# A change to a kernel

A Trainium2 kernel in raw Bass. Each change is traced through the code before it is run; then its result is given, and at the end why.

## The inputs

From the reference program:

~~~python
D_MODEL = 1024
BATCH = 1
SEQ = 512
DEPTH = 1
D_FF = 2816
A_WIDTH = 512
A_GROUPS = 8
A_GROUP_DIM = A_WIDTH // A_GROUPS
CHUNK = 128
B_HEADS = 8
B_QK_DIM = 64
B_V_DIM = 2 * B_QK_DIM
B_WIDTH = B_HEADS * B_V_DIM
ROPE_THETA = 500000.0
ROT_DIM = B_QK_DIM // 4
Q_BLOCK = 128
NORM_EPS = 1e-6
LN_EPS = 1e-5
COL_SIZES = (D_MODEL, D_MODEL, 2 * A_WIDTH,
             B_HEADS * 2 * B_QK_DIM, B_HEADS * 2 * B_QK_DIM, B_WIDTH)
IN_COLS = sum(COL_SIZES)
COL_SPLITS = tuple(int(c) for c in np.cumsum(COL_SIZES)[:-1])
_first_inputs = first_inputs
_narrow_inputs = first_inputs
D_SSM = 512
SSM_GROUP = 16
N_SSM_GROUPS = D_SSM // SSM_GROUP
SSM_STATE = 64
D_ATTN = D_MODEL - D_SSM
HEAD_DIM = 64
N_Q_HEADS = D_ATTN // HEAD_DIM
N_KV_HEADS = 2
Q_PER_KV = N_Q_HEADS // N_KV_HEADS
KV_DIM = N_KV_HEADS * HEAD_DIM
D_IN = D_SSM + D_ATTN + 2 * KV_DIM
WINDOW = 128
BLOCK = 128
N_BUCKETS = 32
MAX_DISTANCE = 128
CONV_WIDTH = 3
N_MOD = 6
EPS = 1e-6
NEG_INF = -1e30
def setup_inputs(seed=0):
    out = dict(first_inputs(seed))
    for name, value in second_inputs(seed + 1).items():
        if name != "x":
            out[name + "_2"] = value
    return out
def setup_inputs(seed=0):
    import zlib
    import numpy as np
    out = dict(_drawn_inputs(seed))
    spreads = {}
    factors = {'a_ln_gain': 4.415,
     'a_ln_bias': 4.485,
     'b_lambda_q1': 53.12,
     'norm1_w_2': 4.799,
     'lam_re_2': 64.0,
     'lam_im_2': 38.496,
     'log_dt_2': 45.56,
     'ssm_b_re_2': 48.976,
     'ssm_b_im_2': 52.64,
     'ssm_c_re_2': 53.52,
     'ssm_c_im_2': 51.296,
     'b_glu_2': 8.0,
     'q_norm_w_2': 8.0,
     'k_norm_w_2': 8.0,
     'sinks_2': 189.535,
     'out_norm_ssm_2': 6.604,
     'out_norm_attn_2': 6.439,
     'norm2_w_2': 4.353,
     'conv_b_2': 8.0}
    for name, (base, spread) in spreads.items():
        noise = np.random.default_rng([zlib.crc32(name.encode()), seed]).standard_normal(out[name].shape)
        drawn = base * np.exp(spread * noise) if base else spread * noise
        out[name] = jnp.asarray(drawn.astype(out[name].dtype))
    for name, factor in factors.items():
        out[name] = (out[name] * factor).astype(out[name].dtype)
    return out
~~~

## The kernel

This version passes the check below. Parts that the changes do not touch are left out, as marked.

~~~python
import itertools
import math
from contextlib import ExitStack
import numpy as np
import concourse.bass as bass
from concourse import mybir
F32 = mybir.dt.float32
F32R = mybir.dt.float32r
BF16 = mybir.dt.bfloat16
I32 = mybir.dt.int32
ALU = mybir.AluOpType
ACT = mybir.ActivationFunctionType
AX = mybir.AxisListType
P = 128
T = 512
TB = T // P
D = 1024
KD = D // P
FF = 2816
KF = FF // P
A_W = 512
A_G = 8
HEADS = 8
QK = 64
ROT = 8
# ... lines 26 to 28 left out
NS = 16
SG = 16
# ... lines 31 to 35 left out
PANEL = 2048
# ... lines 37 to 89 left out
        self.engine, self.semaphore, self.n = engine, semaphore, 0
# ... lines 91 to 94 left out
def build(nc, inp, rel_onehot, out):
# ... lines 96 to 103 left out
    with ExitStack() as ctx:
        def sb(name, shape, dt=F32, scope=ctx):
            return scope.enter_context(nc.sbuf_tensor(name, shape, dt))
        sems = {}
        def S(name):
            if name not in sems:
                sems[name] = ctx.enter_context(nc.semaphore(name))
            return sems[name]
        B = [ctx.enter_context(nc.psum_tensor(f"bank{i}", [P, T], F32)) for i in range(8)]
        ident = sb("ident", [P, P])
        ones = sb("ones", [P, P])
# ... lines 115 to 117 left out
        small = sb("small", [P, 96])
        stat = sb("stat", [P, 96])
# ... lines 120 to 125 left out
        gain1 = sb("gain1", [P, 2 * KD])
# ... lines 127 to 135 left out
        w_raw = [sb(f"w_raw{i}", [P, PANEL]) for i in range(2)]
        w_hi = [sb(f"w_hi{i}", [P, PANEL], F32R) for i in range(2)]
        w_lo = [sb(f"w_lo{i}", [P, PANEL], F32R) for i in range(2)]
        tmp = sb("tmp", [P, 6, T])
# ... lines 140 to 158 left out
        h_hi, h_lo, tz, ca_out = overlay(
# ... lines 160 to 227 left out
        def sum_bank(name):
            return B[5 if name == "ps" else 7]
# ... lines 230 to 244 left out
        NORM_PARTS = {"n1": (KD, KD), "nm": (KD, 2), "n2": (KD, 2), "p1": (KD, 2), "pa": (4, 4), "ps": (4, 4), "p2": (KD, 2)}
        NORMS = list(NORM_PARTS)
        LATE = ("n1", "nm", "n2")
        NORM, NORM_SQ, NORM_SUM, NORM_H, NORM_ROOT = {}, {}, {}, {}, {}
# ... lines 249 to 261 left out
        def wait_x(eng, stage, k, c=1):
            name, first = X_OF[stage]
            tiles = IN_HALVES.get(stage, 0)
            eng.wait_ge(S(name), first + k + (tiles * c if k >= KD - tiles else 0))
# ... lines 266 to 334 left out
        def _(sp):
            def load(n, source, k, c):
# ... lines 337 to 342 left out
                sp.dma_start(panel(w_raw, i, k, c), source).then_inc(S(f"w_landed{i % 2}"), 16)
# ... lines 344 to 387 left out
            for q in range(D // PC):
                sp.dma_start(x_in[:, :, q * PC:(q + 1) * PC], x_v[:, :, q * PC:(q + 1) * PC]).then_inc(S(f"x_landed{q}"), 16)
# ... lines 390 to 417 left out
            for b in range(TB):
                for half in range(2):
                    sp.wait_ge(S(f"out_turned{half}"), b + 1)
                sp.dma_start(out_v[:, b, :], x_in[:, b, :]).then_inc(S("out_stored"), 16)
            sp.wait_ge(S("out_stored"), 16 * TB)
        @block.gpsimd
        def _(pool):
            done = Steps(pool, S("pool_done"))
            done(pool.memset(ones[:], 1.0))
            done(pool.memset(ident[:], 0.0))
            done(pool.memset(causal[:], 0.0))
            done(pool.affine_select(out=ident[:], in_=ident[:], compare_op=ALU.not_equal, fill=1.0, base=0,
# ... lines 430 to 434 left out
            for i, source in enumerate((ident, causal)):
# ... lines 436 to 442 left out
            def beside(name, between, after_first, behind=None):
                first = MOD_AT[name]
                groups = sum(end - start for start, end, mods, _ in PHASES[name] if mods)
                group(0, first, range(MOD_SLOTS))
                between()
                group(0, first, range(MOD_SLOTS, KD))
                after_first()
                with pool.Fori(1, groups) as i:
# ... lines 451 to 461 stand in the diff
            flat = tz_dram.rearrange("h s t c -> (h s t c)").rearrange("(p c) -> p c", p=P)
            copies = P // BESIDE_STEPS
            def tables(i):
                pool.dma_start(flat[:, bass.ds(i * ZEROS, ZEROS)], zero[:]).then_inc(S("zero_stored"), 16)
                pool.dma_start(band_dram.ap()[:, bass.ds(i * copies, copies), :],
                               band[:].unsqueeze(1).to_broadcast([NQ, copies, BAND])).then_inc(S("band_stored"), 16)
            beside("ffn1", cleared, lambda: tables(0), tables)
            def norm(name, before):
                tiles, direct = NORM_PARTS[name]
                for k in range(tiles - direct):
                    wait_x(pool, before, k)
                    done(pool.tensor_tensor(tmp[:, min(k, 1), :], x[:, k, :], x[:, k, :], ALU.mult))
                    if k:
                        ins = pool.tensor_tensor(tmp[:, 0, :], tmp[:, 0, :], tmp[:, 1, :], ALU.add)
                        if k < tiles - direct - 1:
                            done(ins)
                ins.then_inc(S("norm_added"), 1)
            norm("nm", "ffn1")
# ... lines 480 to 489 left out
            norm("n2", "mixer")
# ... lines 491 to 519 left out
            norm("p1", "ffn2")
# ... lines 521 to 523 left out
            norm("p2", "mix2")
        @block.scalar
        def _(act):
            done = Steps(act, S("act_done"))
            def split(n, i=None):
                if i is None:
                    if n >= END:
                        return
                    i = n
                    act.wait_ge(S(f"w_landed{i % 2}"), 16 * (n // 2 + 1))
                    if n >= 2:
                        act.wait_ge(S("pe_done"), used(n - 2))
                else:
                    act.wait_ge(S(f"w_landed{i % 2}"), (n - (i % 2)) * 8 + 16)
                    act.wait_ge(S("pe_done"), (n - 2) * 4 + 4)
                act.copy(w_hi[i % 2][:], w_raw[i % 2][:]).then_inc(S("w_hi_done"), 1)
            def norm_squares(name, tiles, ready, between={}):
                count, direct = NORM_PARTS[name]
                for d in range(direct):
# ... lines 543 to 545 left out
                    if d >= 2:
                        act.wait_ge(S("norm_summed"), NORM_SUM[name] + d - 1)
                    act.activation(tmp[:, 2 + d % 2, :], tiles[:, count - direct + d, :], ACT.Square).then_inc(S("norm_sq"), 1)
            def norm_root(name, width=D):
                act.wait_ge(S("norm_summed"), sums_of(name))
                act.activation(rstd[:], sum_bank(name)[:], ACT.Abs_reciprocal_sqrt, scale=1.0 / width, bias=eps_col).then_inc(S("norm_root"), 1)
            def norm_cast(name, hi=h_hi, shift=None, ks=None):
                for k in range(NORM_PARTS[name][0]) if ks is None else ks:
                    act.wait_ge(S("norm_h"), NORM_H[name] + k + 1)
                    source = tmp[:, 2 + k % 4, :]
                    if shift is None:
                        act.copy(hi[:, k, :], source).then_inc(S("norm_hi"), 1)
                    else:
                        act.activation(hi[:, k, :], source, ACT.Identity, bias=shift(k)).then_inc(S("norm_hi"), 1)
            def half_square(before, k, halves):
                wait_x(act, before, k, halves[-1])
                at = slice(HALF[halves[0]].start, HALF[halves[-1]].stop)
                act.activation(tmp[:, 2 + k % 2, at], x[:, k, at], ACT.Square).then_inc(S("norm_sq"), 1)
            def half_root(name, c):
                act.wait_ge(S("norm_summed"), NORM_SUM[name] + HALF_SUMS * (c + 1))
                act.activation(rstd[:, HALF[c]], half_sum(name, c), ACT.Abs_reciprocal_sqrt, scale=1.0 / D, bias=eps_col).then_inc(S("norm_root"), 1)
            def half_cast(name, shift, items):
                for s in items:
                    k, c = ITEMS[name][s]
                    act.wait_ge(S("norm_h"), NORM_H[name] + s + 1)
                    act.activation(h_hi[:, k, HALF[c]], slot(s), ACT.Identity, bias=shift(k)).then_inc(S("norm_hi"), 1)
            def scaled_hi(name, before, gain, ks):
                for k in ks:
                    wait_x(act, before, k)
                    act.activation(h_hi[:, k, :], x[:, k, :], ACT.Identity, scale=gain(k)).then_inc(S("norm_hi"), 1)
            def turned_angles(angles, sines):
                act.activation(sines, angles, ACT.Sin, scale=-TWO_PI).then_inc(S("rot_made"), 1)
                done(act.activation(angles, angles, ACT.Abs))
                act.activation(angles, angles, ACT.Sin, scale=-TWO_PI, bias=half_pi_col).then_inc(S("rot_made"), 1)
# ... lines 580 to 587 left out
            def stored(i, r):
# ... lines 589 to 591 left out
                act.copy(wb_out[:, r], B[(4, 7)[r]][:].rearrange("p (s w c) -> p s w c", s=2, w=2)).then_inc(S("wb_turned"), 1)
# ... lines 593 to 604 left out
            def swiglu(name):
                base = BASE[name]
                for start, stop, _, extra in PHASES[name]:
# ... lines 608 to 618 left out
                    with act.Fori(start, stop) as i:
                        split(i * 2 + (base + 2), base)
                        for t in range(2):
                            act.wait_ge(S("gate_scaled"), i * 2 + (HID[name] + t + 3))
                            act.activation(tmp[:, t, :], tmp[:, t, :], ACT.Silu).then_inc(S("silu"), 1)
                        split(i * 2 + (base + 3), base + 1)
                        for t in range(2):
                            act.wait_ge(S("hid"), i * 2 + (HID[name] + t + 3))
                            act.copy(hid_hi[:, bass.ds(i * 2 + t, 1), :], tmp[:, 2 + t:3 + t, :]).then_inc(S("hid_hi"), 1)
# ... lines 628 to 635 left out
                    if c in beside:
                        beside[c]()
            act.sem_inc(S("silu"), 2)
            for i, name in enumerate(("ffn1_norm", "c_2")):
                act.dma_start(gain_row[KD * i:KD * i + KD], inp[name].rearrange("o (k p) -> (o k) p", p=P)).then_inc(S("gain_landed"), 16)
            for name in EARLY_ROWS:
# ... lines 642 to 651 stand in the diff
                act.wait_ge(S("angles"), 1)
                for angle, sine, cosine in ((s5[:, 4, :], s5[:, 6, :], s5[:, 7, :]), (ang[:, 0], sin_t[:], cos_t[:])):
                    act.activation(sine, angle, ACT.Sin).then_inc(S("sines"), 1)
                    done(act.activation(cosine, angle, ACT.Abs))
                    act.activation(cosine, cosine, ACT.Sin, scale=-1.0, bias=half_pi_col).then_inc(S("sines"), 1)
            swiglu("ffn1")
# ... lines 658 to 680 left out
            def v_gm_out(b):
                act.wait_ge(S("gmlp_columns"), 1)
                act.activation(vg[:, b, :], v_gm_bank(b)[:], ACT.Gelu, scale=token_roots[:, b:b + 1]).then_inc(S("v_gm_out"), 1)
# ... lines 684 to 689 left out
            act.activation(stat[:, 40:44], stat[:, 36:40], ACT.Sqrt, bias=ln_eps_col).then_inc(S("ln_root"), 1)
            def turned(j):
                dst = (qT, kT)[j // 2]
                for f in range(4):
                    act.wait_ge(S("qk_t"), 4 * j + f + 1)
                    act.copy(dst[:, 4 * (j % 2) + f, :], B[4 + f][:]).then_inc(S("qk_t_out"), 1)
            def queries_keys(j):
# ... lines 697 to 699 left out
                tokens(f"qk{j}", lambda b: act.activation(raw[:, b, :], B[b][:], ACT.Identity, scale=token_roots[:, b:b + 1]).then_inc(S("qk_out"), 1))
                if j == 2:
                    for f in range(4):
                        act.wait_ge(S("ya_h"), 2 * f + 2)
                        act.copy(ya_hi[:, f, :], tmp[:, 4 + f % 2, :]).then_inc(S("ya_hi_out"), 1)
# ... lines 705 to 707 left out
                act.activation(tmp[:, 0:4, :], raw[:], ACT.Square).then_inc(S("qk_sq"), 1)
                act.wait_ge(S("qk_ssq"), j + 1)
                act.activation(stat[:, 0:32], stat[:, 0:32], ACT.Sqrt, scale=1.0 / QK, bias=eps_col).then_inc(S("qk_root"), 1)
            def values(g):
                def moved(b):
                    act.activation(vtok[:, b, g * T:(g + 1) * T], B[b][:], ACT.Identity, scale=token_roots[:, b:b + 1]).then_inc(S("v_out"), 1)
# ... lines 714 to 717 left out
            for f in range(2):
                act.wait_ge(S("ws_t"), f + 1)
                act.copy(wsT[:, 4 * f:4 * f + 4, :], B[6 + f][:].rearrange("p (g t) -> p g t", g=4)).then_inc(S("ws_t_out"), 1)
# ... lines 721 to 739 left out
            def soft(u):
# ... lines 741 to 743 left out
                for m in range(2):
                    bank = 2 * (u % 2) + m
# ... lines 746 to 748 left out
                    act.activation(tmp[:, 2 * s + m, :keys], B[bank][:, :keys], ACT.Exp, bias=stat[:, bank:bank + 1],
                                   accum_out=stat[:, 6 + 2 * s + m:7 + 2 * s + m]).then_inc(S("at_exp"), 1)
            def a_turned(u):
# ... lines 752 to 755 left out
                act.copy(aT[:, u % 2, :keys], B[6][:, :keys]).then_inc(S("at_t_out"), 1)
            def o_out(u):
# ... lines 758 to 760 left out
                act.activation(o_sq[:], o_of(h)[:, i, :], ACT.Square,
                               accum_out=stat[:, 16 + i * HEADS + h:17 + i * HEADS + h]).then_inc(S("at_o"), 1)
# ... lines 763 to 774 left out
            act.activation(stat[:, 16:48], stat[:, 16:48], ACT.Sqrt, scale=1.0 / P, bias=eps_col).then_inc(S("at_root"), 1)
            beside(len(UNITS))
            for h in range(HEADS):
                act.wait_ge(S("yb_h"), h + 1)
                act.copy(yb_hi[:, h, :], tmp[:, h % 4, :]).then_inc(S("yb_hi_out"), 1)
# ... lines 780 to 788 left out
            def m_hi_out(t):
                act.wait_ge(S("m_h"), t + 1)
                act.copy(m_hi[:, t, :], tmp[:, t % 4, :]).then_inc(S("m_hi_out"), 1)
# ... lines 792 to 813 left out
            for b in range(TB):
                act.wait_ge(S("pe_done"), used(n + 1, b + 1))
                act.copy(q2_raw[:, b, :], B[b][:]).then_inc(S("q2_out"), 1)
                act.activation(q_sq[:, b, :], B[b][:], ACT.Square).then_inc(S("q2_out"), 1)
            act.wait_ge(S("qk2_ssq"), 1)
            act.activation(stat[:, 0:32], stat[:, 0:32], ACT.Sqrt, scale=1.0 / QK, bias=eps_col).then_inc(S("qk2_root"), 1)
            split(n + 3)
            for b in range(TB):
                act.wait_ge(S("pe_done"), used(n + 2, b + 1))
                act.copy(k2_raw[:, b, :], B[b][:, 0:NKV * QK]).then_inc(S("kv2_out"), 1)
                act.copy(v2[:, b], B[b][:, NKV * QK:2 * NKV * QK].rearrange("p (n d) -> p n d", n=NKV)).then_inc(S("kv2_out"), 1)
            act.wait_ge(S("kv2_out"), 2 * TB)
            act.activation(k_sq[:], k2_raw[:], ACT.Square).then_inc(S("k2_sq"), 1)
            split(n + 4)
            act.wait_ge(S("qk2_ssq"), 2)
            act.activation(stat[:, 32:40], stat[:, 32:40], ACT.Sqrt, scale=1.0 / QK, bias=eps_col).then_inc(S("qk2_root"), 1)
            for f in range(6):
                act.wait_ge(S("qk2_t"), f + 1)
                if f < 4:
                    act.copy(q2T[:, f, :], B[f][:]).then_inc(S("qk2_t_out"), 1)
                else:
                    act.copy(k2T[:, f - 4, :], B[f - 2][:]).then_inc(S("qk2_t_out"), 1)
# ... lines 836 to 841 left out
            def u_moved(q):
                act.wait_ge(S("u_t"), q + 1)
                act.copy(uc[:, QUAD * q:QUAD * q + QUAD].rearrange("p s t c -> p (s t c)"), u_bank(q)[:]).then_inc(S("u_moved"), 1)
# ... lines 845 to 848 left out
            def sw_exp(u):
# ... lines 850 to 852 left out
                for h in range(4):
                    p = prob[:, u % 2, h, lo:]
                    act.activation(p, p, ACT.Exp, bias=sw_cols(48, u)[:, h:h + 1], accum_out=sw_cols(56, u)[:, h:h + 1]).then_inc(S("sw_exp"), 1)
                act.activation(sw_cols(64, u), sw_cols(64, u), ACT.Exp).then_inc(S("sw_exp"), 1)
            def sw_turned(u):
                if u >= 2:
                    act.wait_ge(S("sw_pv"), u - 1)
                for i, kb in enumerate(SW_BLOCKS[u]):
                    act.wait_ge(S("sw_t"), SW_BEFORE[u] + i + 1)
                    act.copy(pT[:, u % 2, kb, :], B[2 * (u % 2) + kb][:]).then_inc(S("sw_t_out"), 1)
            def sw_out(u):
                b, n = SW_UNITS[u]
                act.wait_ge(S("sw_pv"), u + 1)
                act.copy(yat[:, 2 * n:2 * n + 2, b * P:(b + 1) * P], B[7][:, 0:2 * P].rearrange("p (j q) -> p j q", j=2)).then_inc(S("sw_out"), 1)
            def s5_gelu(tiles):
# ... lines 868 to 871 left out
                for t in tiles:
                    act.wait_ge(S("z_out"), t + 1)
                    act.copy(z_hi[:, t, :], ys[:, t, :]).then_inc(S("z_hi_out"), 1)
# ... lines 875 to 921 left out
            for k in range(4):
                act.activation(yat_sq[:, k, :], yat[:, k, :], ACT.Square).then_inc(S("yat_squared"), 1)
# ... lines 924 to 929 left out
            for k in range(4):
                act.wait_ge(S("glu_out"), k + 1)
                act.activation(ys_sq[:, k, :], ys[:, k, :], ACT.Square).then_inc(S("ys_squared"), 1)
# ... lines 933 to 950 left out
            for part in range(2):
                at = slice(part * PANEL // 2, (part + 1) * PANEL // 2)
                ins = act.copy(w_hi[n % 2][:, at], w_raw[n % 2][:, at])
                if part:
                    ins.then_inc(S("w_hi_done"), 1)
# ... lines 956 to 958 left out
            with act.Fori(0, GU_STEPS) as i:
                for half in range(2):
                    split(i * 2 + (base + 2 + half), base + half)
                    for t in range(2):
                        act.wait_ge(S("pe_done"), i * 8 + (4 * base + 4 * half + 2 * t + 2))
                        act.wait_ge(S("hid"), i * 2 + (HID["ffn3"] + t + 1))
                        act.activation(tmp[:, 2 * half + t, :], B[2 * half + t][:], ACT.Identity,
                                       scale=col_at("conv_w_2:2", i * 2, KF * half + t),
                                       bias=col_at("conv_b_2", i * 2, KF * half + t)).then_inc(S("ffn3_own"), 1)
                for t in range(2):
                    act.wait_ge(S("ffn3_conv"), i * 8 + (2 * t + 14))
                    act.activation(tmp[:, 2 + t, :], tmp[:, 2 + t, :], ACT.Silu).then_inc(S("silu"), 1)
                for t in range(2):
                    act.wait_ge(S("hid"), i * 2 + (HID["ffn3"] + t + 3))
                    act.copy(hid_hi[:, bass.ds(i * 2 + t, 1), :], tmp[:, 4 + t:5 + t, :]).then_inc(S("hid_hi"), 1)
            down("ffn3")
            for b in range(TB):
                act.wait_ge(S("out_t"), 2 * b + 2)
                act.copy(x_in[:, b, T:D], B[(2 * b + 1) % 4][:]).then_inc(S("out_turned1"), 1)
        @block.vector
        def _(dve):
            done = Steps(dve, S("dve_done"))
            def split(n, i=None):
                if i is None:
                    if n >= END:
                        return
                    i = n
                dve.wait_ge(S("w_hi_done"), n + 1)
                if not isinstance(n, int) or n:
                    dve.wait_ge(S("w_split"), n)
                s = i % 2
                dve.tensor_tensor(w_lo[s][:], w_raw[s][:], w_hi[s][:].bitcast(F32), ALU.subtract).then_inc(S("w_split"), 1)
# ... lines 991 to 1002 left out
            def scaled_lo(name, gain, ks):
                for k in ks:
                    dve.wait_ge(S("norm_hi"), NORM[name] + k + 1)
                    dve.scalar_tensor_tensor(h_lo[:, k, :], x[:, k, :], gain(k), h_hi[:, k, :].bitcast(F32), ALU.mult, ALU.subtract)                        .then_inc(S("norm_split"), 1)
            def norm(name, tiles, gain, shift=None, hi=None, lo=None, width=D, panel=None, between={}):
                hi, lo = (h_hi, h_lo) if hi is None else (hi, lo)
                count, at = NORM_PARTS[name][0], NORM[name]
                refined_root(name, width)
                for k in range(count + 1):
                    if k in between:
                        between[k]()
                    if k < count:
                        if k >= 4:
                            dve.wait_ge(S("norm_split"), at + k - 3)
                        dve.scalar_tensor_tensor(tmp[:, 2 + k % 4, :], tiles[:, k, :], gain(k), rstd[:],
                                                 ALU.mult, ALU.mult).then_inc(S("norm_h"), 1)
                    if k == 5 and panel is not None:
                        split(panel)
                    if k:
                        dve.wait_ge(S("norm_hi"), at + k)
                        h, hi_k = tmp[:, 2 + (k - 1) % 4, :], hi[:, k - 1, :].bitcast(F32)
                        if shift is None:
                            ins = dve.tensor_tensor(lo[:, k - 1, :], h, hi_k, ALU.subtract)
                        else:
                            ins = dve.scalar_tensor_tensor(lo[:, k - 1, :], h, shift(k - 1), hi_k, ALU.add, ALU.subtract)
                        ins.then_inc(S("norm_split"), 1)
# ... lines 1029 to 1040 left out
            def half_lo(name, shift, s):
                k, c = ITEMS[name][s]
                dve.wait_ge(S("norm_hi"), NORM[name] + s + 1)
                dve.scalar_tensor_tensor(h_lo[:, k, HALF[c]], slot(s), shift(k), h_hi[:, k, HALF[c]].bitcast(F32), ALU.add, ALU.subtract).then_inc(S("norm_split"), 1)
# ... lines 1045 to 1058 left out
            def s5_matrices():
                dve.wait_ge(S("rot_t_made"), 1)
                dve.wait_ge(S("s5_landed"), 320)
                shape = [P, NS, SG]
# ... lines 1063 to 1101 left out
            def prepared(i, r):
# ... lines 1103 to 1108 left out
                for n, d, table, source, dst in ((0, NPOW, pw, cc, ca), (6, CHUNK, pw_back, bb, wb_in)):
                    shape = [P, 2, d, SG]
# ... lines 1111 to 1249 left out
            dve.memset(small[:, 22:23], LN_EPS).then_inc(S("cols_made"), 1)
# ... lines 1251 to 1254 left out
            dve.tensor_copy(gain1[:], B[6][:, 0:2 * KD]).then_inc(S("x_turned"), 1)
            for k in range(KD):
                dve.wait_ge(S("x_t"), k + 2)
                dve.tensor_copy(x[:, k, :], B[2 + k % 4][:]).then_inc(S("x_turned"), 1)
# ... lines 1259 to 1290 left out
            neg_lam = small[:, 12:13]
            def lambda_exponents():
                dve.wait_ge(S("spread_landed"), 16 * 13)
                for i in range(2):
                    done(dve.tensor_tensor(lam_in[:, 2 * i, :], lam_in[:, 2 * i, :], lam_in[:, 2 * i + 1, :], ALU.mult))
                    done(dve.tensor_reduce(small[:, 8 + i:9 + i], lam_in[:, 2 * i, :], AX.X, ALU.add))
                for i in (0, 2):
                    done(dve.tensor_scalar(gains[:, i, :], gains[:, i, :], QK**-0.5, None, ALU.mult))
            def lambda_value():
                exp(small[:, 10:12], small[:, 8:10], 2)
                done(dve.tensor_tensor(neg_lam, small[:, 11:12], small[:, 10:11], ALU.subtract))
# ... lines 1302 to 1322 left out
            def rotary_angles():
                posf = stat[:, 0:TB]
# ... lines 1325 to 1339 left out
            def s5_factors():
                done(dve.tensor_tensor(f_re, a_re, lr, ALU.mult))
                done(dve.tensor_tensor(t2, a_im, li, ALU.mult))
                done(dve.tensor_tensor(f_re, f_re, t2, ALU.add))
                done(dve.tensor_tensor(f_re, f_re, tv, ALU.mult))
                done(dve.tensor_tensor(f_im, a_im, lr, ALU.mult))
# ... lines 1346 to 1352 stand in the diff
            split(BASE["mixer"] + 1)
            refined_root("nm")
            def part_splits(name):
                n, panels, _ = PART[name]
                for i in range(panels):
                    split(n + i + 2)
            def spread(ap, shape):
                return ap.unsqueeze(2).to_broadcast(shape)
# ... lines 1361 to 1369 left out
            dve.tensor_copy(stat[:, 36:40], tmp[:, 5, 1:2 * TB:2]).then_inc(S("gmlp_columns"), 1)
# ... lines 1371 to 1377 left out
            done(dve.reciprocal(stat[:, 40:44], stat[:, 40:44]))
            dve.wait_ge(S("gmlp_landed"), 64)
            for b in range(TB):
                done(dve.tensor_scalar(vg[:, b, :], vg[:, b, :], tmp[:, 5, 2 * b:2 * b + 1], stat[:, 40 + b:41 + b],
# ... lines 1382 to 1384 left out
            def heads(j, between=None):
# ... lines 1386 to 1388 left out
                dve.tensor_reduce(stat[:, 0:n], tmp[:, 0:4, :].rearrange("p b (h d) -> p (b h) d", d=QK), AX.X, ALU.add).then_inc(S("qk_ssq"), 1)
                dve.wait_ge(S("qk_root"), j + 1)
                done(dve.reciprocal(stat[:, 0:n], stat[:, 0:n]))
                done(dve.tensor_tensor(raw, raw, spread(stat[:, 0:n], [P, n, QK]), ALU.mult))
                done(dve.tensor_tensor(raw, raw, gains[:, j // 2:j // 2 + 1, :].to_broadcast([P, n, QK]), ALU.mult))
                if between is not None:
# ... lines 1395 to 1397 left out
                shape = [P, TB, HEADS, ROT]
                cos_b, sin_b = (a[:].unsqueeze(2).to_broadcast(shape) for a in (cos_t, sin_t))
# ... lines 1400 to 1447 left out
            def row_max(u):
                keys = (UNITS[u][1] + 1) * P
                for m in range(2):
                    bank = 2 * (u % 2) + m
# ... lines 1452 to 1482 left out
            def scale(h):
# ... lines 1484 to 1596 left out
            dve.tensor_reduce(stat[:, 32:40], k_sq[:].rearrange("p b (h d) -> p (b h) d", d=QK), AX.X, ALU.add).then_inc(S("qk2_ssq"), 1)
# ... lines 1598 to 1708 left out
            for b in range(TB):
                dve.wait_ge(S("out_t"), 2 * b + 1)
                dve.tensor_copy(x_in[:, b, 0:T], B[2 * b % 4][:]).then_inc(S("out_turned0"), 1)
        @block.tensor
        def _(pe):
            def products(out_ap, terms, first=True, last=True):
                for i, (stationary, moving) in enumerate(terms):
                    mm = pe.matmul(out_ap, stationary, moving, start=first and i == 0, stop=last and i == len(terms) - 1)
                return mm
            def feature_terms(n, k, c, at, hi, lo, wait=None, k0=0):
                wh, wl = panel(w_hi, n, k, c), panel(w_lo, n, k, c)
# ... lines 1720 to 1729 left out
            def token_terms(n, k, c, b, hi, lo, k0=0, own=block_of):
                wh, wl = panel(w_hi, n, k, c), panel(w_lo, n, k, c)
# ... lines 1732 to 1735 left out
            def stream(out_ap, terms, total, first=True, last=True):
                for i, (stationary, moving) in enumerate(terms):
                    mm = pe.matmul(out_ap, stationary, moving, start=first and i == 0, stop=last and i == total - 1)
                return mm
            def norm(name, only=None):
                tiles, direct = NORM_PARTS[name]
                if direct < tiles:
# ... lines 1743 to 1752 stand in the diff
                        pe.wait_ge(S("ys_squared"), d + 1)
                        square = ys_sq[:, d, :]
                    else:
                        pe.wait_ge(S("norm_sq"), NORM_SQ[name] + d + 1)
                        square = tmp[:, 2 + d % 2, :]
                    pe.matmul(sum_bank(name)[:], ones[:], square, start=direct == tiles and d == 0,
                              stop=d == direct - 1).then_inc(S("norm_summed"), 1)
            def half_sums(name, c, squares):
                bank = half_sum(name, c)
                pe.wait_ge(S("norm_added"), ADDED.index(name) + 1)
                pe.matmul(bank, ones[:], tmp[:, 0, HALF[c]], start=True, stop=False).then_inc(S("norm_summed"), 1)
                for k, n in zip((6, 7), squares):
                    pe.wait_ge(S("norm_sq"), NORM_SQ[name] + n)
                    pe.matmul(bank, ones[:], tmp[:, 2 + k % 2, HALF[c]], start=False, stop=k == 7).then_inc(S("norm_summed"), 1)
            def ready_item(name, k, c, low):
                pe.wait_ge(S("norm_split" if low else "norm_hi"), NORM[name] + ITEMS[name].index((k, c)) + 1)
            def half_terms(n, k, c, at, half, hi, lo, k0=0):
                wh, wl = panel(w_hi, n, k, c), panel(w_lo, n, k, c)
# ... lines 1771 to 1776 left out
            def ready_hi(name):
                return lambda k: pe.wait_ge(S("norm_hi"), NORM[name] + k + 1)
            def by_k(n, banks, hi, lo, wait=None, ks=range(KD), first=0, last=KD - 1, wait_hi=None):
                wh, wl = panel(w_hi, n, KD, PC), panel(w_lo, n, KD, PC)
                for k in ks:
                    if wait_hi:
                        wait_hi(k)
                    for part, terms in enumerate((((wh, hi), (wl, hi)), ((wh, lo),))):
                        if wait and part == (1 if wait_hi else 0):
                            wait(k)
                        for t, bank in enumerate(banks):
                            at = slice(t * P, (t + 1) * P)
                            for i, (w, h) in enumerate(terms):
                                mm = pe.matmul(bank[:], w[:, k, at], h[:, k, :], start=k == first and part == 0 and i == 0,
                                               stop=k == last and part == 1)
                            if k == last and part == 1:
# ... lines 1793 to 1802 stand in the diff
                pe.wait_ge(S("w_split"), n + 1)
                for k in range(KD):
                    for t, bank in enumerate(banks):
                        mm = pe.matmul(bank[:], wl[:, k, t * P:(t + 1) * P], h_hi[:, k, :], start=False, stop=k == KD - 1)
                        if k == KD - 1:
                            mm.then_inc(S("pe_done"), 2)
            def gate_up(name, h_name, free, sums=None):
                base = BASE[name]
                for start, stop, mods, extra in PHASES.get(name, ((1, GU_STEPS, False, None),)):
                    with pe.Fori(start, stop) as i:
                        for half in range(2):
                            if sums and start == 0 and half == 0:
                                first_gate(base, [B[0], B[1]], h_name, sums)
# ... lines 1816 to 1818 left out
                            by_k(base + half, [B[2 * half], B[2 * half + 1]], h_hi, h_lo)
                        if mods:
                            pe.wait_ge(S("mod_step"), i * MOD_STEPS + ((MOD_AT[name] + 1) * MOD_STEPS + MOD_SLOTS))
                            for part in (mod_hi, mod_lo):
                                mm = pe.matmul(B[6][0:8, :], row_of[:], part[:],
                                               start=start == 0 and part is mod_hi, stop=stop == MOD_STOP[name] and part is mod_lo)
# ... lines 1825 to 1828 left out
                    if name in PHASES and stop == GU_STEPS:
                        pe.wait_ge(S("rows_made"), 2 * list(PHASES).index(name) + 2)
                        for s4 in range(4):
                            mm = pe.transpose(B[5][:, 8 * s4:8 * s4 + 8], tmp[0:8, 4, s4 * P:(s4 + 1) * P], ident[0:8, 0:8])
                        mm.then_inc(S("rows_t"), 1)
                    if name == "ffn2" and extra == 0:
                        pe.wait_ge(S("s5_landed"), 320)
                        for part in range(2):
                            for c in range(4):
                                mm = pe.transpose(B[4 + part][:, c * P:(c + 1) * P], c_in[:, part, c].rearrange("p w n -> p (w n)"), ident[:])
                            mm.then_inc(S("c_t"), 1)
            def chunk_pair(i, r):
# ... lines 1841 to 1843 left out
                for s in range(2):
                    for part in range(2):
                        at = (2 * s + part) * P
                        pe.transpose(B[(4, 7)[r]][:, at:at + P], wb_in[:, r, s, part, :], ident[:])
# ... lines 1848 to 1858 left out
            def down(name):
# ... lines 1860 to 1862 left out
                for first, end in ((0, 1), (1, 2)) if name == "ffn2" else ((0, 2), ):
                    with pe.Fori(first, end) as j:
                        for c in range(8):
# ... lines 1866 to 1878 left out
                                        half_sums("p1", 0, (1, 2))
                                continue
                            for t in range(2):
                                terms = feature_terms(base + c, kn, PC, t * P, hid_hi, hid_lo, None, k0)
                                mm = stream(down_bank(name, c // 4 * 2 + t)[:], terms, 3 * kn, c % 4 == 0, c % 4 == 3 or (first == 1 and c == 6))
                                if c % 4 == 3:
                                    mm.then_inc(S("pe_done"), 2)
                            if c % 4 < 3:
                                mm.then_inc(S("pe_done"), 4)
            def idle_products(count, moving):
                for _ in range(count):
                    pe.matmul(B[4][:, 0:moving.shape[1]], ones[:], moving, start=True, stop=True)
            pe.sem_inc(S("mod_acc_free"), 1)
            pe.wait_ge(S("pool_done"), 1)
            idle_products(8, ones[:])
            pe.wait_ge(S("pool_done"), 5)
            pe.wait_ge(S("gain_landed"), 32)
            pe.transpose(B[6][:, 0:2 * KD], gain_row[:], ident[0:2 * KD, 0:2 * KD]).then_inc(S("x_t"), 1)
            for k in range(KD):
                if k >= 4:
                    pe.wait_ge(S("x_turned"), k - 2)
                pe.wait_ge(S(f"x_landed{k * P // PC}"), 16)
# ... lines 1901 to 1907 stand in the diff
                for tile in range(3):
                    n = ROW_COUNTS[tile]
                    pe.transpose(B[4][:, tile * P:tile * P + n], rows[0:n, tile, :], ident[0:n, 0:n]).then_inc(S("rows_t"), 1)
# ... lines 1911 to 1917 stand in the diff
                return free
            gate_up("ffn1", "n1", swiglu_free("ffn1"), first_sums)
            down("ffn1")
            def tokens(name, before, first=None, own=block_of, between=None, inside=None, bank=lambda b: B[b]):
                n = PART[name][0]
                for half in range(2):
                    pe.wait_ge(S("w_split"), n + half + 1)
                    wh, wl = panel(w_hi, n + half, 4, T), panel(w_lo, n + half, 4, T)
                    if first and half == 0:
                        for k in range(4):
                            for wait, terms in ((ready_hi, ((h_hi, wh), (h_hi, wl))), (ready, ((h_lo, wh),))):
                                wait(first)(k)
                                for b in range(TB):
                                    for i, (h, w) in enumerate(terms):
                                        mm = pe.matmul(bank(b)[:], own(h[:, k], b), w[:, k, :], start=k == 0 and wait is ready_hi and i == 0,
# ... lines 1933 to 1937 left out
                    for b in range(TB):
# ... lines 1939 to 1942 left out
                        mm = stream(bank(b)[:], token_terms(n + half, 4, T, b, h_hi, h_lo, 4 * half, own), 12, half == 0, half == 1)
# ... lines 1944 to 1949 left out
            def features(name, evac, before, hi, lo, wait=None, start=0, bank=bank_of, end=None):
                n, panels, outs = PART[name]
                for t in range(start, end or outs):
# ... lines 1953 to 1957 left out
                    elif before:
                        pe.wait_ge(S(before[0]), before[1] - 3 + t)
                    k, c = (4, T) if outs // panels == 4 else (KD, PC)
                    stream(bank(t)[:], feature_terms(n + i, k, c, per * P, hi, lo, wait if t == start else None), 3 * k)\
                        .then_inc(S("pe_done"), 4 // (outs // panels))
            def turn(j):
                pe.wait_ge(S("qk_done"), j + 1)
                for f in range(4):
                    if j:
                        pe.wait_ge(S("qk_t_out"), 4 * (j - 1) + f + 1)
                    elif f >= 2:
# ... lines 1969 to 1971 left out
                    for b in range(TB):
                        mm = pe.transpose(B[4 + f][:, b * P:(b + 1) * P], qk_raw[j % 2][:, b, f * P:(f + 1) * P], ident[:])
                    mm.then_inc(S("qk_t"), 1)
            def turned_roots():
                pe.wait_ge(S("rows_made"), 3)
                for b in range(TB):
                    mm = pe.transpose(B[7][:, b * P:(b + 1) * P], rstd[:, b * P:(b + 1) * P], ident[:])
                mm.then_inc(S("rows_t"), 1)
            wait_x(pe, "ffn1", 5)
            tokens("v_gm", None, "nm", between=lambda: norm("nm"), inside=turned_roots, bank=v_gm_bank)
# ... lines 1982 to 2111 left out
            pe.wait_ge(S("w_hi_done"), n + 2)
# ... lines 2113 to 2125 left out
            for b in range(TB):
                pe.wait_ge(S("q2_out"), 2 * b + 2)
                stream(B[b][:, 0:PC], token_terms(n, KD, PC, b, h_hi, h_lo), 3 * KD).then_inc(S("pe_done"), 1)
# ... lines 2129 to 2331 left out
            for c in range(2):
                stream(tile7_bank(c)[:, HALF[c]], half_terms(n + 3, KD, PC, P, c, h_hi, h_lo), 3 * KD).then_inc(S("pe_done"), 1)
                if c == 0:
                    half_sums("p2", 0, (1, 2))
            def first_step():
# ... lines 2337 to 2347 left out
                def up(k, c):
                    wh = panel(w_hi, n + 1, KD, PC)
                    if (k, c) == (0, 0):
                        pe.wait_ge(S("w_hi_done"), n + 2)
# ... lines 2352 to 2420 left out
~~~

## The check

Each version is built for the chip and then run in the instruction-level simulator with its race detector on. The run must end, and the outputs must be finite and agree with the reference within bounds. A version can fail by a data race, a semaphore race, a deadlock, NaN or inf, wrong values, a read of memory that it has not written, or a refusal by the build. The simulator fills memory that was never written with NaN and refuses most reads of bytes that still belong to an earlier tile.

## Change 1, to the kernel above

~~~diff
--- before.py
+++ after.py
@@ -451,11 +451,6 @@
                     group(i, first, range(KD))
                     if behind:
                         behind(i)
-            for k in range(KD):
-                wait_x(pool, "start", k)
-                if k >= 6:
-                    pool.wait_ge(S("norm_summed"), k - 5)
-                pool.tensor_tensor(tmp[:, k % 6, :], x[:, k, :], x[:, k, :], ALU.mult).then_inc(S("x_squared"), 1)
             def cleared():
                 pool.wait_ge(S("rows_made"), 1)
                 done(pool.memset(zero[:], 0.0))
@@ -642,10 +637,17 @@
                 load_row(act, name)
             act.wait_ge(S("cols_made"), 1)
             act.wait_ge(S("x_turned"), 1)
-            act.activation(small[:, 0:KD], gain1[:, KD:2 * KD], ACT.Silu).then_inc(S("silu_c"), 1)
+            act.activation(small[:, 0:KD], gain1[:, KD:2 * KD], ACT.Silu)
             scaled_hi("n1", "start", lambda k: gain1[:, k:k + 1], range(KD))
-            split(0)
+            act.wait_ge(S("w_landed0"), 16)
+            act.copy(w_hi[0][:, 0:PANEL // 2], w_raw[0][:, 0:PANEL // 2]).then_inc(S("w0_begun"), 1)
+            act.copy(w_hi[0][:, PANEL // 2:], w_raw[0][:, PANEL // 2:]).then_inc(S("w_hi_done"), 1)
             split(1)
+            for b in range(TB):
+                squares = tmp[:, 2 * (b % 2):2 * (b % 2) + 2, :].rearrange("p k t -> p (k t)")
+                done(act.activation(squares, x_in[:, b, :], ACT.Square, accum_out=stat[:, b:b + 1]))
+            for b in range(TB):
+                act.activation(tmp[:, 4, b * P:(b + 1) * P], ident[:], ACT.Identity, scale=stat[:, b:b + 1]).then_inc(S("x_squared"), 1)
             done(act.activation(stat[:, 95:96], eps_col, ACT.Abs_reciprocal_sqrt))
             norm_root("n1")
             def sines():
@@ -1346,7 +1348,7 @@
                 done(dve.tensor_tensor(t2, a_re, li, ALU.mult))
                 done(dve.tensor_tensor(f_im, f_im, t2, ALU.subtract))
                 done(dve.tensor_tensor(f_im, f_im, tv, ALU.mult))
-            dve.wait_ge(S("silu_c"), 1)
+            dve.wait_ge(S("norm_hi"), 1)
             swiglu("ffn1")
             down("ffn1", lambda k: 0.5, (lambda_exponents, lambda_value, s5_step, s5_decay, s5_angle, rotary_angles, lambda: None,
                                          lambda: None, lambda: None, lambda: None, lambda: None, s5_eigenvalue, s5_factors))
@@ -1743,10 +1745,7 @@
                     pe.wait_ge(S("norm_added"), ADDED.index(name) + 1)
                     pe.matmul(sum_bank(name)[:], ones[:], tmp[:, 0, :], start=True, stop=False).then_inc(S("norm_summed"), 1)
                 for d in range(direct) if only is None else only:
-                    if name == "n1":
-                        pe.wait_ge(S("x_squared"), d + 1)
-                        square = tmp[:, d % 6, :]
-                    elif name == "pa":
+                    if name == "pa":
                         pe.wait_ge(S("yat_squared"), d + 1)
                         square = yat_sq[:, d, :]
                     elif name == "ps":
@@ -1793,10 +1792,12 @@
                                 mm.then_inc(S("pe_done"), 2)
             def first_gate(n, banks, h_name, between):
                 wh, wl = panel(w_hi, n, KD, PC), panel(w_lo, n, KD, PC)
-                pe.wait_ge(S("w_hi_done"), n + 1)
+                pe.wait_ge(S("w0_begun"), 1)
                 for wait, h in ((ready_hi, h_hi), (ready, h_lo)):
                     for k in range(KD):
                         wait(h_name)(k)
+                        if h is h_hi and k == KD // 2:
+                            pe.wait_ge(S("w_hi_done"), n + 1)
                         for t, bank in enumerate(banks):
                             pe.matmul(bank[:], wh[:, k, t * P:(t + 1) * P], h[:, k, :], start=k == 0 and h is h_hi, stop=False)
                 between()
@@ -1901,7 +1902,7 @@
                 for b in range(TB):
                     mm = pe.transpose(B[2 + k % 4][:, b * P:(b + 1) * P], x_in[:, b, k * P:(k + 1) * P], ident[:])
                 mm.then_inc(S("x_t"), 1)
-            norm("n1", range(6))
+            idle_products(6, ones[:])
             def first_sums():
                 pe.wait_ge(S("rows_landed"), 16 * (len(ROWS) + 6))
                 pe.wait_ge(S("x_turned"), KD + 1)
@@ -1911,7 +1912,9 @@
                 pe.wait_ge(S("rel_landed"), 32)
                 pe.wait_ge(S("consts_made"), 1)
                 pe.matmul(B[5][0:NQ, 0:BAND], rel[:], oh[:], start=True, stop=True).then_inc(S("rows_t"), 1)
-                norm("n1", (6, 7))
+                for b in range(TB):
+                    pe.wait_ge(S("x_squared"), b + 1)
+                    pe.matmul(sum_bank("n1")[:, b * P:(b + 1) * P], ones[:], tmp[:, 4, b * P:(b + 1) * P], start=True, stop=True).then_inc(S("norm_summed"), KD // TB)
             def swiglu_free(name):
                 def free(i, half):
                     pe.wait_ge(S(("gate_scaled", "hid")[half]), i * 2 + (HID[name] + 2))
~~~

### Trace

1. Hunks in order.
 - Pool: removes the loop that squared `x[:, k, :]` into `tmp[:, k % 6, :]` and incremented `x_squared`, with its waits on `x_turned` and `norm_summed`.
 - ACT: drops the `silu_c` increment, splits panel 0 into two halves (`w0_begun`, `w_hi_done`), squares `x_in[:, b, :]` into `tmp[:, 0:4]` with sums in `stat[:, 0:4]`, and writes four scaled identity blocks into `tmp[:, 4, :]` with `x_squared`.
 - DVE: `silu_c >= 1` becomes `norm_hi >= 1`.
 - PE `norm`: drops the "n1" branch.
 - PE `first_gate`: waits `w0_begun`, then `w_hi_done` at k = 4.
 - PE after the x transposes: `norm("n1", range(6))` becomes `idle_products(6, ones[:])`, which touches B[4].
 - PE `first_sums`: four products into `sum_bank("n1")`, which is B[7], each adding `KD // TB` = 2 to `norm_summed`.

2. Pool removal. Do the waits that leave with the loop protect something else? Next printed are `cleared`, which waits `rows_made`, and `beside`, whose `group` body is left out. The removed `tmp` writes have no reader left under the old scheme, because the PE branch that read them also goes. Whether `group` touches `tmp` cannot be seen.

3. ACT Silu. Is `small[:, 0:8]` complete when DVE sees `norm_hi >= 1`? The increment rides on the first `scaled_hi` activation, issued after the Silu on the same engine. The Trainium skill calls ScalarE's queue strict FIFO, which puts that activation behind the Silu. Any other waiter on `silu_c` would be in unprinted lines; the printed one is replaced.

4. Panel 0 halves. With PANEL = 2048 the halves are columns 0..1023 and 1024..2047. `panel(w_hi, n, KD, PC)` is indexed `wh[:, k, t * P...]`. D // PC loads of x and 8 tiles of PC columns filling 2048 give PC = 256, so k = 0..3 lies in columns 0..1023 and k = 4..7 in the rest. PE waits `w0_begun >= 1` before k = 0 and `w_hi_done >= 1` at k = 4. The second sweep over `h_lo` follows both waits. DVE's `split(0)` waits `w_hi_done >= 1`, set by the second copy. This closes.

5. ACT squares. Has all of `x_in[:, b, :]` landed? `scaled_hi` ran `wait_x(act, "start", k)` through k = 7. Those `x_turned` counts follow PE transposes, which waited on `x_landed{k * P // PC}`, that is 0,0,1,1,2,2,3,3. All four loads are covered. Slots go b = 0 to `tmp[:, 0:2]`, b = 1 to `tmp[:, 2:4]`, b = 2 to `tmp[:, 0:2]`, b = 3 to `tmp[:, 2:4]`, each [128, 1024] against [128, 1024]. The sums are read as `scale` by the following loop; each producer is inside `done(...)`, whose body is left out but which carries a `Steps` counter on `act_done`. Earlier users of `stat[:, 0:4]` and aliases of `x_in` are in unprinted lines.

6. Sum arithmetic. `tmp[:, 4, b*128 + j]` on partition p is ident[p, j] times stat[p, b]. `ones` transposed times that gives stat[j, b] in every partition, the token's sum of squares over 1024 features. The four products use disjoint columns of B[7], each with `start=True`. By the Trainium skill's PSUM page such a start clears bits and leaves data, so the earlier columns survive. `norm_summed` goes 2, 4, 6, 8, matching the eight increments of the old n1 path. Operands are fp32 on both sides. This closes.

7. The new idle products. The helper is `pe.matmul(B[4][:, 0:moving.shape[1]], ones[:], moving, start=True, stop=True)`, so six writes of 128 columns into B[4], with no wait. The neighbours before it: `pe.transpose(B[2 + k % 4][:, b * P:(b + 1) * P], ...)` for k = 0..7. Banks are k = 0: B[2], 1: B[3], 2: B[4], 3: B[5], 4: B[2], 5: B[3], 6: B[4], 7: B[5]. Is DVE finished with B[4] when the idle products start?

8. Counting. `x_t` gets 1 from the gain transpose, then tile k brings it to k + 2. DVE does `dve.wait_ge(S("x_t"), k + 2)`, then `dve.tensor_copy(x[:, k, :], B[2 + k % 4][:])`. `x_turned` is 1 after `gain1` and k + 2 after tile k. PE waits `x_turned >= k - 2` for k >= 4: at k = 4 for 2 (tile 0 copied), at k = 6 for 4 (tile 2 copied, so B[4] is free for tile 6), at k = 7 for 5 (tile 3 copied). The last wait before the idle products is therefore satisfied with tile 3 copied; tiles 4 to 7 may all be pending.

9. Tile 6 sits in B[4] until DVE's copy raises `x_turned` to 8. No line between the tile 7 transposes and `idle_products(6, ones[:])` waits for that. The next PE wait on this count is in `first_sums`, `pe.wait_ge(S("x_turned"), KD + 1)`, after the idle products. That wait stands before the rows are transposed into the same B[4]. PE program order orders the idle writes after the transposes, but nothing orders them against DVE's read of columns 0..127.

10. Could another edge close it? The old call here waited on `x_squared` and wrote B[7], so it neither touched B[4] nor needed such a wait. The earlier `idle_products(8, ones[:])` ran before any x transpose and had no reader. The Trainium skill says a TensorE write and a VectorE read of the same bank and quadrant at once is a collision; ordering needs a semaphore, and none is present. If the write comes first, x tile 6, tokens 0..127, becomes 128.0 throughout, so values suffer too, but the unordered pair is met first.

11. Weighing. The panel halves, the diagonal sums and the counts close; the Silu handoff rests on FIFO order. The B[4] overwrite against the copy of x tile 6 is unordered on every schedule and comes early in the run. The forecast is that the race detector reports PE's idle matmul writing B[4] against DVE's `tensor_copy` of tile 6.

Verdict before the run: it fails with a data race (chance of passing: 4 in 100).

### Result

The version failed with a data race.

~~~text
PsumBankConflict: PSUM bank conflict (core 0): DVE READ(bank4) and the earlier PE WRITE(bank4) both use PSUM bank 4, partitions 0-31, and nothing orders them: the earlier instruction is PE instruction #47 and engine DVE is only synchronized with PE instructions through #37.
Prior Instruction I-6067 :  PE Matmult out=[dt.float32@bank4_set:[[512, 128], [1, 128]]] in=[dt.float32@ones_set:[[128, 128], [1, 128]], dt.float32@ones_set:[[128, 128], [1, 128]]] start_tensor_calc=True stop_tensor_calc=True tile_size=(128, 128) tile_position=(0, 0) 
Current Instruction I-2879 : DVE TensorCopy wait:S[x_t]>=8 out=[dt.float32@x_set+3072:[[4096, 128], [1, 512]]] in=[dt.float32@bank4_set:[[512, 128], [1, 512]]]  update:S[x_turned]++1
~~~

## Trying a fix

Steps 7 to 9 found it: I-6067 is one of the matmuls of `idle_products(6, ones[:])`; I-2879, waiting `x_t` >= 8 and writing at x+3072 = 6 * 512, copies tile 6 from bank 4. A repair can hold PE until that copy makes `x_turned` 8, which is `KD`.

~~~diff
--- before.py
+++ after.py
@@ -1903,4 +1903,5 @@
                     mm = pe.transpose(B[2 + k % 4][:, b * P:(b + 1) * P], x_in[:, b, k * P:(k + 1) * P], ident[:])
                 mm.then_inc(S("x_t"), 1)
+            pe.wait_ge(S("x_turned"), KD)
             idle_products(6, ones[:])
             def first_sums():
~~~

The gain copy gives 1 and tiles 0 to 6 give 7 more, so the wait puts the idle writes after the last read of B[4] by those copies. Tile 7's later increment follows the counted ones on DVE, and its copy needs only transposes already issued, so no cycle appears. The remaining risk is a fault hidden behind the first: a waiter on `silu_c`, or another user of `x_in`, `stat` or `tmp`, in left-out lines. Chance of passing: 82 in 100.

The patched version failed with a data race.

~~~text
RaceCondition: Single-core race (core 0)
READ(w_hi0) without proper synchronization with prior op WRITE(w_hi0) which is Activation instruction #420, but this READ is only synchronized with Activation instructions through #419.
Prior Instruction I-1890 : ACT TensorCopy wait:S[pe_done]>=284 out=[dt.float32r@w_hi0_set:[[2048, 128], [1, 2048]]] in=[dt.float32@w_raw0_set:[[2048, 128], [1, 2048]]]  update:S[w_hi_done]++1
Current Instruction I-9275 :  PE Matmult wait:S[norm_hi]>=17 out=[dt.float32@bank0_set:[[512, 128], [1, 512]]] in=[dt.float32r@h_hi_set:[[4096, 128], [1, 512]], dt.float32r@w_hi0_set:[[2048, 128], [1, 128]]] start_tensor_calc=True stop_tensor_calc=False tile_size=(128, 128) tile_position=(0, 0) 
~~~

### A second try, on top of the first

The first fault is gone; one it hid now shows. I-9275 reads `w_hi0` after waiting `norm_hi` >= 17. "n1" and "nm" account for 8 each, so 17 is the first tile of "n2": likely `first_gate` called for ffn2 through `gate_up`, whose call sites for it are left out. I-1890 is the full-panel copy in ACT `split`, after `pe_done` >= 284, and its signal is `w_hi_done`. The change made `first_gate` wait `w0_begun` >= 1 before k = 0. That semaphore rises once, for ffn1's panel 0, so a later call passes it at once and reads k = 0 to 3 before `w_hi_done` is asked for at k = 4. Step 4 closed this for panel 0 only. A repair can keep `w0_begun` for "n1" and give every other call `w_hi_done` >= n + 1 first.

~~~diff
--- before.py
+++ after.py
@@ -1793,5 +1793,8 @@
             def first_gate(n, banks, h_name, between):
                 wh, wl = panel(w_hi, n, KD, PC), panel(w_lo, n, KD, PC)
-                pe.wait_ge(S("w0_begun"), 1)
+                if h_name == "n1":
+                    pe.wait_ge(S("w0_begun"), 1)
+                else:
+                    pe.wait_ge(S("w_hi_done"), n + 1)
                 for wait, h in ((ready_hi, h_hi), (ready, h_lo)):
                     for k in range(KD):
~~~

For ffn1 nothing changes: half the panel at k = 0, the rest at k = 4. Any other call again waits for its whole panel before the first product, as in the version that passed, and the repeated wait at k = 4 is already satisfied. No increment is added or moved, so the counts stand. The run got as far as "n2", which speaks for the new sums of "n1"; a numerical fault or a later conflict is what remains. Chance of passing: 90 in 100.

The patched version passed the check.

The pass confirms that the two waits together remove both reported faults; the patched version was not run on a chip. The `x_turned` wait gives up the overlap of the idle products with tile 6's copy. The halved panel stays for "n1"; for other names the wait at k = 4 only repeats the earlier one. That the late call belongs to ffn2 was inferred from the count `norm_hi` >= 17; its call site and the lines that fill `NORM` are left out.

## Why change 1 failed

The deciding rule comes from the PSUM page of the Trainium skill: a TensorE write and a VectorE read of one bank and quadrant need a semaphore between them. Before the change, the sums at this place went to B[7], which holds no tile of x.

The second rule is that a semaphore raised once guards one event: a later wait for that same count adds no order with later work. `first_gate` is shared, and its old wait, `w_hi_done >= n + 1`, grew with the panel number, so each caller waited for its own panel.

By the PSUM page, such a write and read of one bank and quadrant at the same time raise an error, and the read mostly returns wrong data. An idle product ahead of the copy would also replace 128 columns of tile 6. A chip is exposed (not run).

The trace in hindsight. The forecast was right about the first failure. Steps 7 to 9 decided it, and they hold: B[4] by `2 + k % 4`, a last wait of `x_turned >= 5`, and tile 6's copy reaching 8.

Step 4's "This closes" holds only for the "n1" call of `first_gate`. The second run showed a later call for which `w0_begun >= 1` already held, so its products for k = 0..3 did not wait for their own panel. Step 11 repeats the slip where it says that the panel halves close. The trace should have asked which other names reach `first_gate`, since its arguments `n` and `h_name` suggest that it is shared.

Steps 1 and 5 take `wait_x(..., "start", k)` to mean `x_turned`, although `X_OF` is left out, and step 5 trusts `done`, whose body is also left out. Step 3 rests on a FIFO queue, which states issue order. The patched version's pass accepts the Silu handoff and the new sums in the simulator, but proves nothing about the chip.

To carry over. When a matmul is added or moved, filler or not, check which PSUM bank it writes and whether the waits before it, taken together, cover every pending access of another engine to that bank and quadrant, counting the semaphore value to the exact tile. When a wait inside a shared helper changes, check it for every caller: a count reached once stays reached and guards no later panel.
